# A change to a kernel

A Trainium2 kernel in raw Bass. Each change is traced through the code before it is run; then its result is given, and at the end why.

## The inputs

From the reference program:

~~~python
D_MODEL = 2048
BATCH = 1
SEQ = 256
DEPTH = 2
CHUNK = 64
Q_BLOCK = 128
N_A = DEPTH // 2
N_B = DEPTH - N_A
RWKV_HEAD = 64
RWKV_HEADS = D_MODEL // RWKV_HEAD
DECAY_LORA = max(32, int(round(1.8 * D_MODEL ** 0.5 / 32)) * 32)
AAA_LORA = max(32, int(round(1.8 * D_MODEL ** 0.5 / 32)) * 32)
GN_EPS = 64e-5
DIFF_HEADS = D_MODEL // 256
DIFF_HEAD_DIM = D_MODEL // DIFF_HEADS // 2
SUBLN_EPS = 1e-5
DEEPNORM_ALPHA = (2.0 * DEPTH) ** 0.25
DEEPNORM_BETA = (8.0 * DEPTH) ** -0.25
LN_EPS = 1e-5
DEPTH_2 = 1
N_META = 16
POOL_WIDTH = D_MODEL // 2
POOL_WINDOWS = (2, 4, 8, 16)
N_POOL_GROUPS = len(POOL_WINDOWS)
POOL_GROUP_DIM = POOL_WIDTH // N_POOL_GROUPS
CONV_WIDTH = D_MODEL // 2
CONV_KERNEL = 31
D_FF = 4 * D_MODEL
IN_COLS = POOL_WIDTH + 2 * CONV_WIDTH + 2 * D_MODEL
RMS_EPS = 1e-6
_drawn_inputs = setup_inputs
def setup_inputs(seed=0):
    out = dict(first_inputs(seed))
    for name, value in second_inputs(seed + 1).items():
        if name != "x":
            out[name + "_2"] = value
    return out
def setup_inputs(seed=0):
    import zlib
    import numpy as np
    out = dict(_drawn_inputs(seed))
    spreads = {}
    factors = {'a_mu_lora': 5.28,
     'a_w1': 8.0,
     'a_w2': 8.0,
     'a_k_k': 7.893,
     'a_k_a': 5.662,
     'a_gn_g': 5.921,
     'a_gn_b': 22.965,
     'b_lambda': 8.0,
     'b_subln_g': 7.82,
     'ln_b': 3.906,
     'b_dw_2': 3.358,
     'conv_ln_b_2': 6.52}
    for name, (base, spread) in spreads.items():
        noise = np.random.default_rng([zlib.crc32(name.encode()), seed]).standard_normal(out[name].shape)
        drawn = base * np.exp(spread * noise) if base else spread * noise
        out[name] = __import__('jax').numpy.asarray(drawn.astype(out[name].dtype))
    for name, factor in factors.items():
        out[name] = (out[name] * factor).astype(out[name].dtype)
    return out
~~~

## The kernel

This version passes the check below. Parts that the changes do not touch are left out, as marked.

~~~python
from contextlib import ExitStack
import numpy as np
import concourse.bass as bass
from concourse import mybir
F32 = mybir.dt.float32
F32R = mybir.dt.float32r
ALU = mybir.AluOpType
ACT = mybir.ActivationFunctionType
AX = mybir.AxisListType
P = 128
T = 256
C = 2048
KT = C // P
HEADS, N = 32, 64
CH = 64
# ... lines 16 to 19 left out
RING = 4
SLABS = 8
GW = 512
DECAY = float(np.exp(-0.5))
# ... lines 24 to 27 left out
LAM_INIT = 0.8 - 0.6 * float(np.exp(-0.3))
TAPS = 31
FIRST_HEAD, PER = 9, 6
WINDOWS = (2, 4, 8, 16)
CONST = {}
def constants():
# ... lines 34 to 40 stand in the diff
        parts[f"level{lv}"] = ((s // (2 * m) == t // (2 * m)) & ((s // m) % 2 == 1) & ((t // m) % 2 == 0)) * 1.0
    parts["blocks"] = (s // 16 == np.arange(4)[None, :]) * 1.0
    parts["restart"] = np.tile((np.arange(T)[None, :] % CH != 0) * 1.0, (P, 1))
    parts["ones"] = np.ones((P, P))
    at = 0
    for name, a in parts.items():
        CONST[name] = (at, a.shape[1])
        at += a.shape[1]
    return np.ascontiguousarray(np.concatenate(list(parts.values()), 1).astype(np.float32))
CONSTANTS = constants()
def distances():
    q, k = np.arange(2)[None, :, None] * P + np.arange(P)[:, None, None], np.arange(T)[None, None, :]
    return np.where(k // CH <= q // CH, -np.abs(q - k) * 1.0, -1e30).astype(np.float32)
# ... lines 54 to 68 left out
    def do(self, ins, sig=None):
        sig = sig or self.own
        ins.then_inc(sig.sem, 1)
        sig.n += 1
        self.past.append((sig.sem, sig.n))
    def prev(self, back=1):
        self.eng.wait_ge(*self.past[-back])
def program(nc, ins, out):
    ctx = ExitStack()
    with ctx:
# ... lines 79 to 87 left out
        M = sb("M", [P, KT, N])
        gn_row = sb("gn_row", [P, GW])
        gC = sb("gC", [P, KT, T // CH])
        small = sb("small", [P, 256])
# ... lines 92 to 97 left out
        R = sb("regions", [P, 7, 4096])
        ps = ctx.enter_context(nc.psum_tensor("ps", [P, 8, 512], F32))
        ab_dram = nc.dram_tensor("ab_scratch", [CH, 2, 4, HEADS // 2, N], F32)
        gate_dram = nc.dram_tensor("gate_scratch", [P, KT, T], F32)
        def cs(name):
            return cst[:, CONST[name][0]:CONST[name][0] + CONST[name][1]]
        def ve(name, j=None):
            a, n = VEC[name]
            return vec[:, a:a + n] if j is None else vec[:, a + j:a + j + 1]
        def bank(b, n=1):
            return ps[:, b, :] if n == 1 else ps[:, b:b + n, :].rearrange("p b n -> p (b n)")
        raw_loaded = [sem(f"raw_loaded{q}") for q in range(RING)]
# ... lines 110 to 116 stand in the diff
            sqq_ready sq_free accq_ready tile_mm d_ready sq1_ready
            xh_ready n_hi q4_ready th_ready acc_act
            acc_dve extra_loaded meta_loaded grp_loaded lam_ready lam_exp lam_done sc_mm
            sc_read sc_ready e_ready at_ready att_mm attT_ready o_mm ostd_ready on_ready ot_mm ot_ready zb_ready
# ... lines 121 to 123 left out
        S = {n: sem(n) for n in names}
# ... lines 125 to 165 left out
        rk = [by_two(vtmp[1 + i], 2) for i in range(2)]
        tmpA = [R[:, 6, 1024 * i:1024 * (i + 1)] for i in range(4)]
        w1s = R[:, 6, 0:2 * KT * LORA].rearrange("p (a k n) -> p a k n", a=2, k=KT)
        w2s = R[:, 1, :].rearrange("p (a n) -> p a n", a=2)
        xx, xa = KR[:, :, 0, :], (KR[:, :, 1, :], R[:, 4, :].rearrange("p (k t) -> p k t", k=KT))
        hw = [R[:, 6, 3072 + i * T:3072 + (i + 1) * T] for i in range(2)]
        MIXES = ("mu_k", "mu_r", "mu_v", "mu_g")
# ... lines 173 to 179 stand in the diff
        fold_acc, fold_tmp, cmean, accQ, accS = (r6(256, 512), r6(768, 512), r6(1280, T), r6(1536, T),
                                                        r6(1792, T))
        sq1 = [r6(2048 + T * i, T) for i in range(4)]
        sqq, r2 = (r6(3072, 1024), M[:].rearrange("p k n -> p (k n)")), r6(0, T)
        dsum, lnrow = r6(0, T), r6(128, P)
        dg = r6(768, 512).rearrange("p (b a t) -> p b a t", b=2, a=2)
        mean2, msq2, var2, std2, rstd2, nb2 = (small[:, 240 + 2 * i:242 + 2 * i] for i in range(6))
        q4, q4sq = small[:, 252:254], small[:, 254:256]
        lnc = lambda n: lnv[:, 16 * n:16 * n + 16]
        LN_G, LN_B, POST, GG, BG, GP = (0, 1), (2, 3), 4, 5, 6, 7
        EARLY = 8
        four_t = lambda t_: t_.rearrange("p (k t) -> p k t", t=T)
# ... lines 192 to 197 stand in the diff
        AB, Tm, Yl = [R[:, 1, 3072 * i:3072 * i + 1024] for i in range(2)], R[:, 1, 2048:3072], R[:, 1, 1024:2048]
        blocks = lambda t_: t_.rearrange("p (b s t) -> p b s t", b=4, s=16)
        diag, inv, terms = blocks(Tm), blocks(Yl), R[:, 1, 0:1024]
        packed_ab = Tm.rearrange("p (c q t) -> p c q t", c=4, q=HEADS // 2)
# ... lines 202 to 210 left out
        side = lambda p: slice(N * p, N * p + N)
        gsums, gvars, gstd = small[:, 144:160], small[:, 160:176], small[:, 176:192]
# ... lines 213 to 228 left out
        a5 = lambda at, n: R[:, 5, at:at + n]
# ... lines 230 to 237 left out
        sm = lambda at, n: small[:, 64 + at:64 + at + n]
# ... lines 239 to 272 left out
        def split_hi(act, G, q):
            act.wait_ge(raw_loaded[q % RING], 16 * (2 * G + 1 + q // RING))
            if not (isinstance(G, int) and G == 0 and q < RING):
                act.wait_ge(slab_used, SLABS * G + q - RING + 1)
            nc.scalar.activation(whi[:, q % RING], wraw[:, q % RING], ACT.Copy).then_inc(hi_ready, 1)
        def split_lo(dve, G, q):
            dve.wait_ge(hi_ready, SLABS * G + q + 1)
            nc.vector.tensor_tensor(wlo[:, q % RING], wraw[:, q % RING], whi[:, q % RING].bitcast(F32),
                                    ALU.subtract).then_inc(lo_ready, 1)
        def group_slabs(eng, split, G, hook=None, slabs=SLABS, start=0):
            for u in range(start, slabs):
                g, q = (G, RING + u) if u < RING else (G + 1, u - RING)
                if not isinstance(g, int) or g < GROUPS:
                    split(eng, g, q)
                if hook:
                    hook(u)
        def store_out(eng, tb, c):
            cols = slice(c * GW, (c + 1) * GW)
# ... lines 291 to 293 left out
        def _(sp):
            def load_x(i, k0, k1):
                sp.dma_start(xT[:, k0:k1, :], xT_ap[:, k0:k1, 1:T + 1]).then_inc(S[f"x_loaded{i}"], 16)
            def load_group(G, w, col, first=False, w_rest=None, slabs=range(SLABS)):
                v = w.rearrange("(k p) n -> p k n", p=P)
                for q in slabs:
# ... lines 300 to 304 left out
                    if not (first and q < RING):
                        sp.wait_ge(lo_ready, SLABS * G + q - RING + 1)
# ... lines 307 to 341 left out
        def _(pool):
            def load_gain(n):
                for p in range(2):
                    pool.dma_start(gn_rows[n][side(p)].rearrange("t (i m) -> t i m", m=P),
                                   ins["a_gn_g"][0:1].rearrange("o (i a m) -> o a i m", a=2, m=P)[:, p, 4 * n:4 * n + 4]
                                   .broadcast_to([N, 4, P])).then_inc(S["gain_loaded"], 16)
            load_gain(0)
            pool.wait_ge(S["rk_bc"], 4)
# ... lines 350 to 352 left out
            def load_ab(c):
                for p in range(2):
                    pool.dma_start(AB[c % 2][side(p), :].rearrange("p (q n) -> p q n", n=N), ab_dram[:, p, c]).then_inc(S["ab_loaded"], 16)
# ... lines 356 to 377 left out
            pool.dma_start(lam, ins["b_lambda"][0:1].rearrange("o a n -> o (a n)").broadcast_to([P, 512]).rearrange("p (a n) -> p a n", a=4)).then_inc(S["extra_loaded"], 16)
# ... lines 379 to 381 left out
            pool.dma_start(rowsB[:, 0, :], ins["g_pre_mix_2"][0:1, :].broadcast_to([P, C])).then_inc(S["meta_loaded"], 16)
# ... lines 383 to 386 left out
            pool.dma_start(grow, ins["g_post_mlp_2"][0:1, :].broadcast_to([P, C])).then_inc(S["extra_loaded"], 16)
        @block.tensor
        def _(pe):
            mm = nc.tensor.matmul
# ... lines 391 to 396 left out
            def ws_group(G, outs, n, xh, xl, x_ready=None, hook=None, half_hook=None, slabs=SLABS):
                for q in range(slabs):
                    pe.wait_ge(lo_ready, SLABS * G + q + 1)
# ... lines 400 to 413 left out
            def wm_group(G, outs, xh, xl, first=True, last=True, x_ready=None, k0=0, hook=None, ready=S["xs_ready"]):
                for q in range(SLABS):
                    pe.wait_ge(lo_ready, SLABS * G + q + 1)
                    for kk in range(2):
# ... lines 418 to 420 left out
                        for tb in range(2):
                            c = slice(tb * P, (tb + 1) * P)
# ... lines 423 to 427 left out
            def wm_last(G, outs, xh, xl, k0):
                at = [(q, kk, tb) for q in range(RING) for kk in range(2) for tb in range(2)]
                at += [(q, kk, tb) for tb in range(2) for q in range(RING, SLABS) for kk in range(2)]
                for q, kk, tb in at:
                    if kk == tb == 0:
                        pe.wait_ge(lo_ready, SLABS * G + q + 1)
# ... lines 434 to 438 left out
            ones, one = cs("ones"), cs("ones")[:, 0:1]
            def keep_warm(n, b, lhs=cs("ones"), rhs=cs("ident")):
                for _ in range(n):
                    mm(ps[:, b, 0:P], lhs, rhs, start=True, stop=True)
            block = lambda t_, tb: t_[:, tb * P:(tb + 1) * P]
            def last_group(G, xh, xl, hook, after):
                outs = [ps[:, b, 0:T] for b in (2, 3, 6, 7)]
                ws_group(G, [(o, True) for o in outs], T, xh, xl, hook=hook, slabs=SLABS - 2)
                for b in range(4):
                    c = slice(b * P, (b + 1) * P)
                    for q in (SLABS - 2, SLABS - 1):
                        if b == 0:
                            pe.wait_ge(lo_ready, SLABS * G + q + 1)
# ... lines 452 to 457 left out
            def token_sums(i, centred):
                def after(b):
# ... lines 460 to 463 left out
                    if centred:
                        for tb in range(2):
                            mm(ps[:, 0, tb:tb + 1], block(dsum, tb), one, start=tb == 0, stop=False, skip_group_check=True)
                    for tb in range(2):
                        mm(ps[:, 5, 2 + tb:3 + tb], block(accQ, tb), one, start=tb == 0, stop=False, skip_group_check=True)
                    for tb in range(2):
                        mm(ps[:, 5, 2 + tb:3 + tb], block(sq1[2], tb), one, start=False, stop=False, skip_group_check=True)
                    if centred:
                        pe.wait_ge(S["d_ready"], 4 * i + 4)
                        for tb in range(2):
                            m_ = mm(ps[:, 0, tb:tb + 1], block(H[:, 15, :], tb), one, start=False, stop=True, skip_group_check=True)
                        m_.then_inc(S["stat_mm"], 1)
                    pe.wait_ge(S["sq1_ready"], 4 * i)
                    for tb in range(2):
                        m_ = mm(ps[:, 5, 2 + tb:3 + tb], block(sq1[3], tb), one, start=False, stop=True, skip_group_check=True)
                    m_.then_inc(S["stat_mm"], 1)
                return after
            def mean_of(i):
                def hook(q):
                    if q == 1:
                        pe.wait_ge(S["stat_dve"], BY_DVE[f"fold{i}"])
                        mm(ps[:, 4, 0:T], ones, accS, start=True, stop=True).then_inc(S["stat_mm"], 1)
                return hook
            def spread(i, terms):
                for a_, term in enumerate(terms):
                    pe.wait_ge(S["stat_dve"], BY_DVE[f"{term}{i}"])
                    for tb in range(2):
                        m_ = mm(block(ps[:, SPREAD[a_], :], tb), ones, dg[:, tb, a_, :], start=True, stop=True)
                    m_.then_inc(S["stat_mm"], 1)
            by_chunk = lambda name: lambda k: XS[name] + chunk_of[k] + 1
            def lora_z(h):
                if h < 4:
                    return
                for k in range(4 * (h - 4) // 3, 4 * (h - 3) // 3):
# ... lines 498 to 500 left out
                    for i in range(2):
                        m_ = mm(ps[0:LORA, 6 + i, 0:T], w1s[:, i, k, :], xa[i][:, k, :], start=k == 0, stop=k == KT - 1)
                        m_.then_inc(S["lora_z"], 1)
            def lora_zz(q):
                for n_ in (2 * q - 2, 2 * q - 1):
# ... lines 506 to 513 left out
                    for j in (2 * j2, 2 * j2 + 1):
                        m_ = mm(ps[:, 4 + n_ % 4, (j % 2) * T:(j % 2 + 1) * T], w2s[0:LORA, i, j * P:(j + 1) * P],
                                hw[i][0:LORA, :], start=True, stop=True)
                    m_.then_inc(S["lora_zz"], 1)
            pe.wait_ge(S["warm_ready"], 1)
            keep_warm(28, 7, warm, warm)
            for s in range(4):
                if s >= 2:
# ... lines 522 to 535 stand in the diff
                if s < 2:
                    pe.wait_ge(S["kraw_ready"], 3 + s)
                else:
                    pe.wait_ge(S["acc_free_dve"], s - 1)
# ... lines 540 to 554 stand in the diff
                if g == 0:
# ... lines 556 to 563 stand in the diff
            for s in range(4):
                if s < 2:
                    pe.wait_ge(S["acc_free_dve"], 3 + s)
                else:
                    pe.wait_ge(S["acc_act"], s - 1)
                wm_group(G0["v"] + s, [bank(2 * (s % 2)), bank(2 * (s % 2) + 1)], ahi, alo,
                         x_ready=(lambda k: XS["v"] + k // 2 + 1) if s == 0 else None, hook=rk_hook(s) if s else bc)
            cols = lambda q: slice(q * N, (q + 1) * N)
            def within_tokens(f, o_bank, lhs, rhs, first=True, last=True):
                for i, p in SLOTS:
                    m_ = mm(ps[side(p), o_bank, cols(i)], lhs(f, i, p), rhs(f, i, p), start=first and i == 0, stop=last,
                            skip_group_check=True)
                return m_
            def into_tokens(fs, o_bank, lhs, rhs, first=True, last=True, sig=None):
                for i, p in SLOTS:
                    for f in fs:
                        m_ = mm(ps[side(p), o_bank + f, cols(i)], lhs(f, i, p), rhs(f, i, p), start=first and i == 0, stop=last,
# ... lines 581 to 583 left out
            def into_channels(o_bank, lhs, rhs, first=True, last=True, sig=None):
                for i, p in SLOTS:
                    for f in range(2):
                        m_ = mm(ps[side(f), o_bank + p, cols(i)], lhs(f, i, p), rhs(f, i, p), start=first and i == 0, stop=last,
# ... lines 588 to 590 left out
            flat = lambda t_: lambda f, i, p: t_[side(p), cols(8 * f + i)]
            key = lambda t_, c: lambda f, i, p: t_[side(f), i, c, p, :]
            chan = lambda t_, *at: lambda f, i, p: t_[(side(f), 2 * i + p) + at]
            def level(kind, c, f, lv):
                m_ = (c * 2 + lv - 4) * 2 + f
                ts = slice(c * CH, (c + 1) * CH)
                if kind == "ab":
                    if c > 1:
                        pe.wait_ge(S["ab_ready"], 2 * c - 3 + f)
                    else:
                        pe.wait_ge(S["rk_taken"], 1)
                        pe.wait_ge(S["bcm_ready"], 4)
                    into_tokens((f,), AB_BANK[c], key(Bc, c), chan(KR, 0, ts), sig=S["ab_mm"])
                if kind == "gather":
                    pe.wait_ge(S["ab_ready"], 6)
                    pe.wait_ge(S["ab_packed"], 4)
                    for t in range(16):
                        for p in range(2):
                            m_ = mm(ps[side(p), 6 + t // 8, cols(t % 8)], packed_ab[side(p)].rearrange("p c q t -> p (c q) t")[:, :, t],
                                    cs("ident64")[side(p), :], start=True, stop=True)
                    m_.then_inc(S["blocks_mm"], 1)
                if kind == "scatter":
                    pe.wait_ge(S["inv_ready"], 1)
                    pe.wait_ge(S["blocks_ready"], 1)
                    for t in range(16):
                        for p in range(2):
                            m_ = mm(ps[side(p), 6 + t // 8, cols(t % 8)], inv[side(p)].rearrange("p b s t -> p (b s) t")[:, :, t],
                                    cs("ident64")[side(p), :], start=True, stop=True)
# ... lines 619 to 647 left out
            for it in range(4):
                ts = slice(it * CH, (it + 1) * CH)
                am = lambda a_: lambda f, i, p: AM[side(p), 8 * f + i, a_, :]
                state = lambda f, i, p: M[side(f), 2 * i + p, :]
                value = lambda f, i, p: V[side(p), it, i, cols(f)]
                tok = lambda a_: lambda f, i, p: BKt[side(p), a_, i, cols(f)]
                def turn(t_, o_bank):
                    for i in range(KT // 2):
                        m_ = nc.tensor.transpose(ps[:, o_bank + i // 4, (i % 4) * P:(i % 4 + 1) * P], t_[:, i, it].rearrange("p a t -> p (a t)"), cs("ident"))
# ... lines 657 to 659 left out
                for n_ in range(2):
# ... lines 661 to 666 left out
                    for i, p in SLOTS[8 * n_:8 * n_ + 8]:
                        for f in range(2):
                            m_ = mm(ps[side(p), 2 + 2 * n_ + f, (i % 4) * P:(i % 4 + 1) * P].rearrange("p (a t) -> p a t", a=2),
                                    Kc[side(f), i, it, p, :], KR[side(f), 2 * i + p, :, ts], start=True, stop=True)
# ... lines 671 to 719 left out
            def lnv_turn(q):
                if q == 3:
                    pe.wait_ge(S["row_loaded"], 80)
                    nc.tensor.transpose(ps[:, 6, 0:80], lnrow[0:80, :], cs("ident")[0:80, 0:80]).then_inc(S["stat_mm"], 1)
# ... lines 724 to 789 left out
                            m_ = nc.tensor.transpose(ps[:, 6, n_ * P:(n_ + 1) * P], attn[:, n_ * P:(n_ + 1) * P], cs("ident"))
# ... lines 791 to 916 left out
                            m_ = nc.tensor.transpose(block(ps[:, 4 + 2 * (c % 2) + tb, :], k % 4), block(H[:, k, :], tb), cs("ident"))
                    m_.then_inc(S["stat_mm"], 1)
            for half in range(2):
# ... lines 920 to 932 left out
                def down_pair(i, s, parts):
# ... lines 934 to 936 left out
                        for part in parts:
# ... lines 938 to 947 left out
        def _(act):
            a = nc.scalar.activation
            st = Steps(act, S["act_step"])
            sig = {k: Signal(v) for k, v in S.items()}
            act.dma_start(vec[:, 0:HEAD_VEC], ins["vectors"][:, 0:HEAD_VEC]).then_inc(S["vec_loaded"], 16)
            def part(stage, u):
                if stage:
                    act.wait_ge(S["xs_ready"], SLABS * stage + max(u - 1, 0))
                for k in (2 * u, 2 * u + 1):
                    if stage == 0 and k in (0, 2, 4, 8):
                        act.wait_ge(S[f"x_loaded{(0, 2, 4, 8).index(k)}"], 16)
                    st.do(a(mixed(stage, k), xT[:, k, :], ACT.Copy, scale=rest(MIXES[stage], k)), sig["xp_ready"] if k % 2 else None)
            def mix_hi(stage, u):
                act.wait_ge(S["xm_ready"], SLABS * stage + u + 1)
                st.do(a(ahi[:, 2 * u:2 * u + 2, 0:T], mixed_pair(stage, u), ACT.Copy), sig["xa_hi"])
# ... lines 963 to 973 left out
            for u in range(RING):
                part(0, u + 1)
                split_hi(act, 0, u)
# ... lines 977 to 1001 left out
            for s in range(4):
                G = G0["k"] + s
                mix_r = next_mix(1, s)
                group_slabs(act, split_hi, G, (first_group, lora_loads, sigmoids, lambda u: (sigmoids(8 + u), mix_r(u)))[s]
                            if s != 2 else lambda u: (sigmoids(u), mix_r(u)))
                act.wait_ge(slab_used, SLABS * (G + 1))
                for i in range(2):
                    st.do(a(as_tiles(Kc[:, 2 * s + i]), in_tiles(four_t(bank(2 * (s % 2) + i))), ACT.Copy),
                          sig["kraw_ready"] if i else None)
                if s == 1:
                    act.wait_ge(S["lora_z"], 2 * KT)
                    st.do(a(hw[0][0:LORA, :], ps[0:LORA, 6, 0:T], ACT.Tanh), sig["lora_h"])
                    st.do(a(hw[1][0:LORA, :], ps[0:LORA, 7, 0:T], ACT.Copy), sig["lora_h"])
            act.wait_ge(S["dec_done"], 1)
            st.do(a(gC[:], KR[:, :, 1, CH - 1::CH], ACT.Exp, scale=-DECAY))
            def key_part(t):
# ... lines 1018 to 1020 left out
                j4 = slice(4 * g, 4 * g + 4)
                cum = KR[:, j4, 1, :]
                if w == 0:
                    if g:
                        act.wait_ge(S["kp_dve"], 2 * g - 1)
                    for i in range(2):
                        st.do(a(as_tiles(by_two(tmpA[2], 2)[:, i]), in_tiles(cum[:, 2 * i:2 * i + 2, :]), ACT.Exp, scale=DECAY),
# ... lines 1028 to 1030 left out
                if w == 2:
                    if g:
                        act.wait_ge(S["kp_dve"], 2 * g)
                    for b in range(4):
                        st.do(a(tile_of(by_two(tmpA[3], 2), b), tile_of(Bc, 4 * g + b), ACT.Identity, scale=ve("k_a", 4 * g + b),
                                bias=ka1[:, 4 * g + b:4 * g + b + 1]), sig["kp_act"] if b == 3 else None)
                if w == 3:
                    if g:
                        act.wait_ge(S["ss_done"], g)
                    for b in range(4):
                        st.do(a(chunks(tmpA[1][:, b * T:(b + 1) * T]), tile_of(Kc, 4 * g + b), ACT.Square, scale=ve("k_k", 4 * g + b)),
                              sig["sq_ready"] if b == 3 else None)
# ... lines 1043 to 1053 stand in the diff
                    key_part(8 * s + u)
# ... lines 1055 to 1073 stand in the diff
                                ps[side(c % 2), 2 * (s % 2) + c // 2, :].rearrange("t (i a m) -> t i a m", i=2, a=2)[:, :, p], ACT.Copy),
                              sig["acc_act"] if c == 3 and p else None)
            def bonus(c, h0, h1):
                if c == 0 and h0 == 0:
# ... lines 1078 to 1080 left out
                for h in range(h0, h1):
                    i, f = divmod(h, 2)
                    at = KT * c + h
                    st.do(a(bonus_of(c)[:, h * N:(h + 1) * N], V[:, c, i, f * N:(f + 1) * N], ACT.Identity, scale=rk_sums[:, at:at + 1],
                            bias=v_mean[:, at:at + 1]),
                          sig["bonus_ready"] if h == HEADS // 2 - 1 else None)
            def take_ab(c):
                if c == 0:
                    act.wait_ge(S["xs_ready"], XS["z"])
                for f in range(2):
                    act.wait_ge(S["ab_mm"], 2 * c + f + 1)
                    st.do(a(TTs[:, c, f * GW:(f + 1) * GW], bank(AB_BANK[c] + f), ACT.Copy, scale=-1.0), sig["ab_ready"])
            def store_ab(c):
                act.wait_ge(S["ab_ready"], 2 * c + 2)
                for p in range(2):
                    act.dma_start(ab_dram[:, p, c], TTs[side(p), c, :].rearrange("p (q n) -> p q n", n=N)).then_inc(S["ab_stored"], 16)
            def take_blocks():
                act.wait_ge(S["blocks_mm"], 1)
                st.do(a(diag.rearrange("p b s t -> p (b s) t"), bank(6, 2).rearrange("p (t s) -> p s t", t=16), ACT.Copy), sig["blocks_ready"])
            def place_blocks():
                act.wait_ge(S["blocks_mm"], 2)
                act.wait_ge(S["ab_stored"], 128)
                for b in range(4):
                    st.do(a(TTs.rearrange("p c (q n) -> p (c q) n", n=N)[:, :, 16 * b:16 * b + 16], bank(6, 2).rearrange("p (t h) -> p h t", t=16),
                            ACT.Copy, scale=cs("blocks")[:, b:b + 1]), sig["blocks_ready"])
# ... lines 1106 to 1117 left out
            for s in range(4):
                G = G0["g"] + s
                group_slabs(act, split_hi, G, g_hook(s))
                act.wait_ge(slab_used, SLABS * (G + 1))
# ... lines 1122 to 1128 left out
            def gn_sqrt(i, h0=0, h1=16):
# ... lines 1130 to 1132 left out
                st.do(a(gstd[:, h0:h1], gvars[:, h0:h1], ACT.Sqrt), sig["gn_std"])
            for it in range(4):
                for u in range(4 if it < 3 else 0):
# ... lines 1136 to 1138 left out
                    st.do(a(BKt[:, u // 2, 4 * (u % 2):4 * (u % 2) + 4, :], bank(u).rearrange("p (i m) -> p i m", i=4), ACT.Copy), sig["tok_ready"])
# ... lines 1140 to 1143 left out
                for f in range(2):
                    act.wait_ge(S["w_mm"], 2 * it + f + 1)
                    st.do(a(Wt[:, f * GW:(f + 1) * GW], bank(f), ACT.Copy), sig["w_sb"])
                if it:
                    gn_sqrt(it - 1)
                for f in range(2):
                    act.wait_ge(S["u_mm"], 2 * it + f + 1)
                    st.do(a(U[:, f * GW:(f + 1) * GW], bank(2 + f), ACT.Copy, scale=-1.0), sig["u_sb"])
                    if it == 3 and f == 0:
                        bonus(3, 10, 13)
                for f in range(2):
                    act.wait_ge(S["y_mm"], 2 * it + f + 1)
                    st.do(a(Yn[:, it, :].rearrange("p (i f n) -> p i f n", f=2, n=N)[:, :, f, :],
                            bank(4 + f).rearrange("p (i n) -> p i n", n=N), ACT.Copy), sig["y_sb"])
# ... lines 1158 to 1160 left out
            def z_hi(j2):
                act.wait_ge(S["z_f"], j2 + 1)
                st.do(a(ahi[:, 2 * j2:2 * j2 + 2, 0:T], zt[j2 % 4].rearrange("p (b t) -> p b t", b=2), ACT.Copy), sig["z_hi"])
            for j2 in range(7):
# ... lines 1165 to 1167 left out
                if 3 <= j2 < 6:
                    split_hi(act, G0["wout"], j2 + 1)
            z_hi(7)
            split_hi(act, G0["wout"], 7)
            def mean_hook(i):
                def hook(u):
                    if u == 0:
                        act.wait_ge(S["stat_mm"], MM[f"mean{i}"])
                        st.do(a(cmean, ps[:, 4, 0:T], ACT.Copy, scale=1.0 / (12 * P)), sig["stat_act"])
# ... lines 1177 to 1266 left out
            def evac_stage(name, n, evac, hook=None, start=0):
                for s in range(n):
                    G = G0[name] + s
                    group_slabs(act, split_hi, G, (lambda u, s=s: hook(8 * s + u)) if hook else None, start=start if s == 0 else 0)
                    act.wait_ge(slab_used, SLABS * (G + 1))
# ... lines 1272 to 1317 left out
            def four_hi(src_, k0, c, ready, n, done, G):
                act.wait_ge(ready, n)
                act.wait_ge(slab_used, SLABS * G + (k0 + 4 * c) // 2 + 2)
# ... lines 1321 to 1464 left out
            def residual(t):
# ... lines 1466 to 1469 left out
                if t in (42, 46, 50, 54):
                    c = (t - 42) // 4
                    act.wait_ge(S["stat_mm"], MM[f"turn{c}"])
                    st.do(a(Htok[:, :, c * GW:(c + 1) * GW], ps[:, 4 + 2 * (c % 2):6 + 2 * (c % 2), :], ACT.Copy), sig["th_ready"])
            for half in range(2):
                evac_stage(f"up{half}", 8, lambda s: up_evac(half, s), None if half else residual, start=0 if half else 4)
                for s in range(8):
                    group_slabs(act, split_hi, G0[f"down{half}"] + s, squared(s // 2 - 1) if half and s >= 2 and s % 2 else None)
            for tb in range(2):
# ... lines 1479 to 1482 left out
                st.do(a(rstd_[:, tb:tb + 1], rsm[:, tb:tb + 1], ACT.Sqrt, bias=eps6), sig["sstd"])
# ... lines 1484 to 1486 left out
        def _(dve):
            tt, ts_, stt = nc.vector.tensor_tensor, nc.vector.tensor_scalar, nc.vector.scalar_tensor_tensor
            st = Steps(dve, S["dve_step"])
# ... lines 1490 to 1492 left out
            st.do(ts_(lnv[:, 0:64], vec[:, 0:64], -1.0, 1.0, ALU.mult, ALU.add), sig["rest_ready"])
            st.do(ts_(ka1, ve("k_a"), -1.0, 1.0, ALU.mult, ALU.add))
# ... lines 1495 to 1501 left out
            def mix_lo(stage, u):
                k2 = slice(2 * u, 2 * u + 2)
# ... lines 1504 to 1523 left out
            def first_group(u):
# ... lines 1525 to 1529 left out
                k4 = slice(4 * u - 16, 4 * u - 12)
                if u == RING:
                    st.do(ts_(xx[:, :, 0:1], xT[:, :, 0:1], -1.0, None, ALU.mult))
# ... lines 1533 to 1536 left out
            def scans(u):
                if u < 3 or u > 6:
                    return
                for j in range(4 * u - 12, 4 * u - 8):
                    dve.wait_ge(S["lora_s1"], j + 1)
                    st.do(nc.vector.tensor_tensor_scan(KR[:, j, 1, :], cs("restart"), KR[:, j, 0, :], 0.0, ALU.mult, ALU.add),
                          sig["dec_done"] if j == KT - 1 else None)
            for s in range(4):
# ... lines 1545 to 1547 left out
                group_slabs(dve, split_lo, G0["k"] + s,
                            (first_group, lambda u: lora_in(2 * u + 6, 2 * u + 7) if u < 5 else None, lambda u: (scans(u), mix_r(u)), mix_r)[s])
            def key_part(t):
# ... lines 1551 to 1553 left out
                j4 = slice(4 * g, 4 * g + 4)
                keys = R[:, 5, 1024 * g:1024 * (g + 1)]
                st.prev()
                if w == 0:
                    dve.wait_ge(S["kp_act"], 3 * g + 1)
                    st.do(tt(tmpA[0], keys, tmpA[2], ALU.mult), sig["kp_dve"])
# ... lines 1560 to 1565 left out
                if w == 2:
                    dve.wait_ge(S["lora_s1"], 2 * KT)
                    dve.wait_ge(S["kp_act"], 3 * g + 3)
                    for j in range(4 * g, 4 * g + 4):
                        st.do(stt(tile_of(Bc, j), tile_of(Bc, j), ve("k_k", j), tile_of(by_two(tmpA[0], 2), j % 4), ALU.mult, ALU.mult))
                if w == 3:
                    dve.wait_ge(S["sq_ready"], g + 1)
                    st.do(tt(keys, tmpA[3], tmpA[0], ALU.mult), sig["kp_dve"])
            def r_hook(s):
                mix_v = next_mix(2, s)
                def hook(u):
                    key_part(8 * s + u)
# ... lines 1578 to 1586 stand in the diff
                j4 = slice(4 * s, 4 * s + 4)
                dve.wait_ge(slab_used, SLABS * (G0["r"] + s + 1))
                dve.wait_ge(S["gi_ready"], s + 1)
                st.do(tt(KR[:, j4, 1, :], KR[:, j4, 1, :], ps[:, 2 * (s % 2):2 * (s % 2) + 2, :].rearrange("p b (c t) -> p (b c) t", c=2), ALU.mult),
# ... lines 1591 to 1598 stand in the diff
                          sig["bcm_ready"] if i else None)
            def rk_terms(s):
                if s >= 2:
                    dve.wait_ge(S["rk_bc"], s - 1)
                for b in range(4):
                    st.do(stt(tile_of(rk[s % 2], b), tile_of(Kc, 4 * s + b), ve("r_k", 4 * s + b), chunks(KR[:, 4 * s + b, 1, :]),
                              ALU.mult, ALU.mult), sig["rk_ready"] if b == 3 else None)
            def v_hook(s):
                mix_g = next_mix(3, s)
                def hook(u):
                    if s == 0 and u in (2, 4, 6):
                        unit_keys(u // 2 - 1)
                    if s == 1 and u == 0:
                        unit_keys(3)
                    if u == 1:
# ... lines 1614 to 1620 stand in the diff
                group_slabs(dve, split_lo, G0["v"] + s, v_hook(s))
            def heads(t_, h=16):
                return t_.rearrange("p (h n) -> p h n", h=h)
            def y_of(i):
                return heads(Yn[:, i, :])
            def gn_variance(i, n_=0, h0=0, h1=16):
# ... lines 1627 to 1635 left out
                st.do(ts_(gvar, gvar, 1.0 / N, GN_EPS, ALU.mult, ALU.add), sig["gn_var"])
            def gn_part2(i, n_=0, h0=0, h1=16):
                dve.wait_ge(S["gn_std"], i + n_ + 1)
                st.prev()
                st.do(nc.vector.reciprocal(gsums[:, h0:h1], gstd[:, h0:h1]))
                st.prev()
                y = y_of(i)[:, h0:h1, :]
                st.do(tt(y, y, gsums[:, h0:h1].unsqueeze(2).broadcast_to([P, h1 - h0, N]), ALU.mult))
                st.prev()
                dve.wait_ge(S["gain_loaded"], 64)
                for n in range(h0 // 8, (h1 + 7) // 8):
                    at, end = max(h0, 8 * n), min(h1, 8 * n + 8)
                    y_ = y_of(i)[:, at:end, :]
                    st.do(tt(y_, y_, heads(gn_rows[n], 8)[:, at - 8 * n:end - 8 * n, :], ALU.mult))
# ... lines 1650 to 1652 left out
            def pack_ab(c):
                dve.wait_ge(S["ab_ready"], 2 * c + 2)
                for b in range(4):
                    x_, w_ = heads(TTs[:, c, :])[:, :, 16 * b:16 * b + 16], cs("blocks")[:, b:b + 1]
# ... lines 1657 to 1659 left out
                    else:
                        st.do(ts_(packed_ab[:, c], x_, w_, None, ALU.mult))
            def centre_values(s):
                dve.wait_ge(S["acc_act"], s + 1)
                v_ = V[:, :, 2 * s:2 * s + 2, :].rearrange("p c i (f n) -> p c (i f) n", n=N)
# ... lines 1665 to 1667 left out
                st.do(ts_(mean, mean, 1.0 / N, None, ALU.mult))
                st.prev()
                st.do(tt(v_, v_, mean.unsqueeze(3).broadcast_to([P, 4, 4, N]), ALU.subtract), sig["v_centred"])
                if s == 3:
                    st.prev()
                    st.do(tt(v_mean, v_mean, rk_sums, ALU.mult), sig["v_centred"])
            def substitute(t):
# ... lines 1675 to 1679 left out
                st.do(tt(prod, inv[:, :, 0:t, 0:t], diag[:, :, 0:t, t].unsqueeze(2).broadcast_to([P, 4, t, t]), ALU.mult))
                st.prev()
                st.do(nc.vector.tensor_reduce(inv[:, :, 0:t, t], prod, AX.X, ALU.add), sig["inv_ready"] if t == 15 else None)
            def first_turn(c, f):
                fs = slice(f * GW, (f + 1) * GW)
# ... lines 1685 to 1689 left out
            def level(kind, c, f, lv):
                m_ = (c * 2 + lv - 4) * 2 + f
                fs = slice(f * GW, (f + 1) * GW)
                if kind == "y":
# ... lines 1694 to 1698 left out
                    st.do(tt(heads(Yl[:, fs], 8), heads(bank(4 + f), 8), cs(f"level{lv}").unsqueeze(1).broadcast_to([P, 8, CH]), ALU.mult),
# ... lines 1700 to 1723 left out
            for s in range(4):
                group_slabs(dve, split_lo, G0["g"] + s, g_hook(s))
            def state(it):
                for p in range(2):
# ... lines 1728 to 1733 left out
                    st.do(tt(new, add, gC[:, p::2, it].unsqueeze(2).broadcast_to([P, 8, N]), ALU.mult), sig["m_sb"])
# ... lines 1735 to 2193 left out
            for half in range(2):
# ... lines 2195 to 2198 left out
                for s in range(4):
                    for part in range(2):
                        G = G0[f"down{half}"] + 2 * s + part
# ... lines 2202 to 2204 left out
                    dve.wait_ge(slab_used, SLABS * (G + 1))
# ... lines 2206 to 2262 left out
~~~

## The check

Each version is built for the chip and then run in the instruction-level simulator with its race detector on. The run must end, and the outputs must be finite and agree with the reference within bounds. A version can fail by a data race, a semaphore race, a deadlock, NaN or inf, wrong values, a read of memory that it has not written, or a refusal by the build. The simulator fills memory that was never written with NaN and refuses most reads of bytes that still belong to an earlier tile. The race detector takes semaphore waits and drains, with what follows from them, as order. Queue order serves between TensorE's matmuls and transposes, except in the row-tile case below; on another engine it does not order a compute instruction's write after an earlier compute instruction's read, whatever the distance. It also counts as data races, when nothing orders them, two engines on one PSUM bank and 32-partition quadrant, reads included; two matmuls from different row tiles of one tiling mode into one bank and quadrant; and two Pool instructions in which different Q7 cores both read or both write the same 16 partitions, the cores being counted from each operand's start partition. A wait on an engine's compute instruction covers its earlier compute instructions. Most reads of SBUF or PSUM bytes last written under another tensor's name are refused, padding included.

## Change 1, to the kernel above

~~~diff
--- before.py
+++ after.py
@@ -34,7 +34,8 @@
     p = np.arange(P)
     s, t = (p % CH)[:, None], np.arange(CH)[None, :]
     parts = {"ident": np.eye(P), "ident64": (s == t) * 1.0}
-    parts["sel2"] = (p[:, None] // N == np.arange(2)[None, :]) * 1.0
+    parts["sel2"] = (p[:, None] // N == np.arange(32)[None, :]) * 1.0
+    parts["spread"] = (p[:, None] % 32 == p[None, :] // N) * 1.0
     parts["causal"] = np.concatenate([(s < t), (s <= t)], 1) * 1.0
     for lv in (4, 5):
         m = 1 << lv
@@ -110,7 +111,7 @@
         hi_ready, lo_ready, slab_used = sem("hi_ready"), sem("lo_ready"), sem("slab_used")
         names = """vec_loaded params_loaded x_loaded0 x_loaded1 x_loaded2 x_loaded3 w1_loaded lora_loaded rest_ready xp_ready
             xm_ready xa_ready xa_hi xs_ready lora_z lora_h lora_zz lora_s1 dec_done kraw_ready kp_act kp_dve acc_free_dve
-            act_step dve_step gi_ready ss_done sq_ready rn_ready rnr_ready rnx_ready rnx_bc bcm_ready rk_ready rk_bc rk_taken gain_loaded
+            act_step dve_step gi_ready ss_done sq_ready rn_ready rnr_ready rnx_bc bcm_ready rk_ready rk_bc rk_taken gain_loaded
             bonus_ready late_loaded0 late_loaded1 silu_ready gate_stored ab_mm ab_ready ab_stored ab_loaded ab_packed inv_ready inv_ones v_centred ks_fixed blocks_mm blocks_ready am_mm am_ready first_mm state_mm tok_mm tok_ready lv_y lv_ysb lv_z
             lv_m lv_t gn_var gn_std warm_ready w_mm w_sb u_mm u_sb y_mm y_sb m_mm m_sb yn_ready zt_mm z_f
             z_hi row_loaded out_stored x_reloaded stat_mm stat_act stat_dve
@@ -173,7 +174,8 @@
         rest = lambda mu, k: lnv[:, VEC[mu][0] + k:VEC[mu][0] + k + 1]
         HEAD_VEC = VEC["w_dw"][0]
         rk_sums, v_mean = small[:, 0:64], lnv[:, 64:128]
-        rn, ka1 = small[:, 0:64].rearrange("p (b h) -> p b h", b=2), small[:, 128:144]
+        rn, ka1 = tmpA[1].rearrange("p (g t) -> p g t", g=4), small[:, 128:144]
+        rn_sums = ps[:, 6:8, :].rearrange("p a (g t) -> p (a g) t", g=2)
         H = R[:, 4, :].rearrange("p (k t) -> p k t", k=KT)
         xre = R[:, 5, :].rearrange("p (k t) -> p k t", k=KT)
         r6 = lambda at, n: R[:, 6, at:at + n]
@@ -192,6 +194,8 @@
         gate_at = [four_t(R[:, 0, 0:EARLY * T]), four_t(R[:, 2, 0:(KT - EARLY) * T])]
         late = lambda at, j: at[j // EARLY][:, j % EARLY:j % EARLY + 2, :].rearrange("p k t -> p (k t)")
         zt = [R[:, 3, 512 * i:512 * (i + 1)] for i in range(4)]
+        def rn_halves(i):
+            return ps[:, 4:8, i * T:(i + 1) * T]
         def wk(at, n):
             return work[:, at:at + n]
         TTs = R[:, 0, :].rearrange("p (c n) -> p c n", c=4)
@@ -522,14 +526,13 @@
                     pe.wait_ge(S["kraw_ready"], s - 1)
                 ws_group(G0["k"] + s, packed(2 * (s % 2)), T, ahi, alo, (lambda k: k // 2 + 1) if s == 0 else None,
                          {2: lora_zz, 3: lambda q: lora_zz(8 + q)}.get(s), lora_z if s == 1 else None)
+            row4 = lambda b: slice(32 * b, 32 * b + 32)
             def ss(t):
                 for g, at in enumerate(SS_AT):
                     if t == at:
                         pe.wait_ge(S["sq_ready"], g + 1)
                         for b in range(4):
-                            for tb in range(2):
-                                m_ = mm(ps[:, 6, tb * HEADS + 8 * g + 2 * b:][:, 0:2],
-                                        tmpA[1][:, b * T + tb * P:b * T + (tb + 1) * P], cs("sel2"), start=True, stop=True)
+                            m_ = mm(rn_sums[row4(b), g, :], cs("sel2"), tmpA[1][:, b * T:(b + 1) * T], start=True, stop=True)
                         m_.then_inc(S["ss_done"], 1)
             pe.wait_ge(S["params_loaded"], 32)
             for s in range(4):
@@ -540,15 +543,14 @@
                 ws_group(G0["r"] + s, packed(2 * (s % 2)), T, ahi, alo, (lambda k: XS["r"] + k // 2 + 1) if s == 0 else None,
                          lambda q, s=s: ss(8 * s + q))
             def bc(q):
-                if q % 2:
-                    g = q // 2
-                    pe.wait_ge(S["rnx_ready"], g + 1)
-                    if g >= 2:
-                        pe.wait_ge(S["bcm_ready"], g - 1)
-                    for b in range(4):
-                        for tb in range(2):
-                            m_ = nc.tensor.transpose(ps[:, 4 + 2 * (g % 2) + b // 2, (b % 2) * T + tb * P:][:, 0:P],
-                                                     tmpA[g][:, (tb * 4 + b) * P:(tb * 4 + b + 1) * P], cs("ident"))
+                if q in (1, 5):
+                    if q == 1:
+                        pe.wait_ge(S["rnr_ready"], 1)
+                    else:
+                        pe.wait_ge(S["bcm_ready"], 2)
+                    for i in range(2):
+                        for b in range(4):
+                            m_ = mm(rn_halves(i)[:, b, :], cs("spread")[row4(b), :], rn[row4(b), q // 4 * 2 + i, :], start=True, stop=True)
                     m_.then_inc(S["rnx_bc"], 1)
             def rk_products(g):
                 pe.wait_ge(S["rk_ready"], g + 1)
@@ -556,8 +558,10 @@
                     pe.wait_ge(S["bcm_ready"], 4)
                 for c in range(4):
                     for i in range(2):
-                        at = 2 * (KT // 2 * c + 2 * g + i)
-                        m_ = mm(ps[:, 6, at:at + 2], rk[g % 2][:, i, c].rearrange("p a t -> p (a t)"), cs("sel2"), start=True, stop=True)
+                        at = KT // 2 * c + 2 * g + i
+                        for h in range(2):
+                            for a in range(2):
+                                m_ = mm(ps[side(a), 6 + h, at:at + 1], rk[g % 2][side(h), i, c, a, :], ones[side(h), 0:1], start=True, stop=True)
                 m_.then_inc(S["rk_bc"], 1)
             def rk_hook(s):
                 return lambda q: rk_products(s - 1) if q == 2 else rk_products(3) if (s, q) == (3, 5) else None
@@ -1043,11 +1047,6 @@
                 if w == 4:
                     act.wait_ge(S["kp_act"], 3 * g + 2)
                     st.do(a(cum, cum, ACT.Exp, scale=-DECAY), sig["gi_ready"])
-            def spread_rn(g):
-                if g == 0:
-                    act.wait_ge(S["rnr_ready"], 1)
-                st.do(a(tmpA[g].rearrange("p (b h n) -> p b h n", b=2, h=8),
-                        rn[:, :, 8 * g:8 * g + 8].unsqueeze(3).broadcast_to([P, 2, 8, N]), ACT.Copy), sig["rnx_ready"])
             def r_hook(s):
                 mix_v = next_mix(2, s)
                 def hook(u):
@@ -1055,19 +1054,17 @@
                     mix_v(u)
                     if (s, u) == (2, 5):
                         act.wait_ge(S["ss_done"], 4)
-                        st.do(a(small[:, 0:64], ps[:, 6, 0:64], ACT.Sqrt), sig["rn_ready"])
-                    if (s, u) == (2, 7):
-                        spread_rn(0)
+                        st.do(a(rn, rn_sums, ACT.Sqrt), sig["rn_ready"])
                 return hook
             for s in range(4):
                 group_slabs(act, split_hi, G0["r"] + s, r_hook(s))
             for s in range(4):
                 G = G0["v"] + s
                 mix_g = next_mix(3, s)
-                group_slabs(act, split_hi, G, (lambda u: spread_rn(u + 1) if u < 3 else None) if s == 0 else mix_g)
+                group_slabs(act, split_hi, G, None if s == 0 else mix_g)
                 act.wait_ge(slab_used, SLABS * (G + 1))
                 if s == 0:
-                    act.wait_ge(S["rnx_bc"], 4)
+                    act.wait_ge(S["rnx_bc"], 2)
                 for c in range(4):
                     for p in range(2):
                         st.do(a(V[side(p), c, 2 * s:2 * s + 2, :],
@@ -1578,9 +1575,9 @@
                     mix_v(u)
                     if (s, u) == (2, 6):
                         dve.wait_ge(S["rn_ready"], 1)
-                        st.do(ts_(small[:, 0:64], small[:, 0:64], 1e-12, None, ALU.max))
+                        st.do(ts_(rn, rn, 1e-12, None, ALU.max))
                         st.prev()
-                        st.do(nc.vector.reciprocal(small[:, 0:64], small[:, 0:64]), sig["rnr_ready"])
+                        st.do(nc.vector.reciprocal(rn, rn), sig["rnr_ready"])
                 return hook
             for s in range(4):
                 group_slabs(dve, split_lo, G0["r"] + s, r_hook(s))
@@ -1591,8 +1588,8 @@
                       sig["acc_free_dve"])
             def unit_keys(g):
                 j4 = slice(4 * g, 4 * g + 4)
-                dve.wait_ge(S["rnx_bc"], g + 1)
-                bcst = ps[:, 4 + 2 * (g % 2):6 + 2 * (g % 2), :].rearrange("p b (c t) -> p (b c) t", c=2)
+                dve.wait_ge(S["rnx_bc"], g // 2 + 1)
+                bcst = rn_halves(g % 2)
                 st.do(tt(KR[:, j4, 0, :], KR[:, j4, 0, :], bcst, ALU.mult))
                 for i in range(2):
                     st.do(tt(as_tiles(Bc[:, 2 * g + i]), as_tiles(Bc[:, 2 * g + i]), in_tiles(bcst[:, 2 * i:2 * i + 2, :]), ALU.mult),
@@ -1614,7 +1611,7 @@
                         rk_terms(s)
                     if (s, u) == (3, 6):
                         dve.wait_ge(S["rk_bc"], 4)
-                        st.do(nc.vector.tensor_copy(rk_sums, ps[:, 6, 0:64]), sig["rk_taken"])
+                        st.do(nc.vector.tensor_copy(rk_sums.rearrange("p (n h) -> p h n", h=2), ps[:, 6:8, 0:32]), sig["rk_taken"])
                     mix_g(u)
                 return hook
             for s in range(4):
~~~

### Trace

1. The hunks, in order.
- Constants: `sel2` grows from 2 to 32 columns, and `spread` adds 128.
- Names: `rnx_ready` goes.
- Views: `rn` moves from `small[:, 0:64]` to `tmpA[1]` as [128, 4, 256]. `rn_sums` is banks 6 and 7 as [128, 4, 256]. `rn_halves(i)` is half i of banks 4 to 7.
- `ss`: four matmuls per group into 32-partition strips of banks 6/7.
- `bc`: acts at q = 1 and 5 with K=32 matmuls into banks 4 to 7.
- `rk_products`: 64x64 tiles into banks 6 and 7.
- ACT: `spread_rn` goes, the Sqrt covers `rn_sums`, and the wait becomes `rnx_bc` 2.
- DVE: max and reciprocal run on `rn`, `unit_keys` waits for `g // 2 + 1`, and `rk_sums` is gathered from two banks.

2. Constants. Growth is 30 + 128 = 158 fp32, or 632 bytes per partition. `CONST` offsets come from the array shapes, so `cs` follows them. The declaration of `cst` is left out, as are other tensor sizes, so no total can be formed. PE waits `params_loaded` 32 before the r groups, where both constants are first used.

3. `ss`, g = 0, b = 0: lhsT `sel2` is [128, 32], rhs is `tmpA[1][:, 0:256]`, and the output is partitions 0-31 of bank 6, columns 0-255. Column 0 of `sel2` selects channels 0-63 and column 1 selects 64-127; columns 2-31 are zero. For g = 3, b = 3, the output is partitions 96-127 of bank 7, columns 256-511. Four strips times four groups fill every element of `rn_sums`, so the Sqrt meets no unwritten PSUM. Each product is complete in one matmul, so clearing the bits of a bank x quadrant does not change earlier data; the Trainium skill's PSUM page says `first_mm` clears bits, not data. Start partitions 0/32/64/96 are legal column tiles by the TensorE page.

4. Bank 7 is new for `ss`. Could a LoRA result still be read there? `lora_zz` wrote banks 4 to 7 in k groups 2 and 3, and the ACT hooks of those groups run `sigmoids`. The squares that raise `sq_ready` are issued by ACT in the r stage, after those hooks. `pe.wait_ge(S["sq_ready"], g + 1)` covers the earlier ACT reads. The r groups themselves write through `packed(2 * (s % 2))`, in banks 0 to 3.

5. Does `rn` in `tmpA[1]` destroy squares still needed? At (2, 5) ACT waits `ss_done` 4, so PE has read all four groups. Only w == 3 writes squares there in the printed lines, and `sq_ready` 4 must precede `ss_done` 4, so the last square is already past. Later writes to that region before the v stage would have to be in left-out lines (the mixing buffers). Old code kept live data in `tmpA[1]` up to `ss_done` 4 and again from v, u = 0; the new span bridges r groups 2 and 3. No printed writer falls in the gap.

6. Sqrt, max and reciprocal. ACT raises `rn_ready`, DVE waits for it, `st.prev()` separates max from reciprocal, and the latter raises `rnr_ready`. Rows 32b+2 to 32b+31 hold 0, then 1e-12, then 1e12: finite. The spread multiplies them by zero, giving 0.

7. `bc(1)`: `q // 4 * 2 + i` gives groups 0 and 1. `bc(5)` gives 2 and 3. For b, lhsT is `spread[32b:32b+32, :]` and rhs is `rn[32b:32b+32, g, :]`, so output channel m takes row 32b + m // 64. That is head m // 64 of tile 4g + b, the wanted norm, and token order is unchanged. Four different row tiles run: do any share a bank? b writes only bank 4 + b, for both halves. Banks 4, 5, 6 and 7 each see one row tile. The `rnr_ready` wait also puts the Sqrt's read of banks 6 and 7 before this overwrite.

8. `unit_keys(0)` and `(1)` wait for `rnx_bc` 1, raised after both halves are complete. `bc(5)` waits `bcm_ready` 2, and each call raises it once, at i = 1; that covers DVE's earlier reads of both halves. `unit_keys(2)` and `(3)` wait for 2. The operand is [128, 4, 256] like `KR[:, j4, 0, :]`, and `in_tiles` already takes strided slices of `cum`.

9. Can `bc(5)` deadlock? `bcm_ready` 2 comes from DVE at v group 0, u = 4. Its slab split needs ACT's split of slab 0 of the next group, which waits `slab_used` 8G + 5. PE reaching hook q = 5 has issued slabs 0 to 4, which is exactly enough even if the hook precedes slab 5's matmuls. DVE at u = 2 needs `rnx_bc` 1, issued at q = 1. The u = 6 wait for `rnx_bc` 2 lies after u = 4. ACT does not wait inside this group's hooks, so it feeds the splits. The chain advances.

10. ACT's wait before V evacuation is now 2, which is the final count: two calls, one increment each. PE's last read of `rn` therefore precedes V, wherever V lies. A wait left at 4 would have hung; none is printed.

11. `rk_products`. For g = 0, c = 0, i = 0 the column is 0; for g = 3, c = 3, i = 1 it is 24 + 6 + 1 = 31. Inputs on `side(h)` give row tile h, and the target is bank 6 + h. Column tile a lands on `side(a)`. Do both row tiles meet in one bank? No, h fixes the bank. All 128 partitions of columns 0-31 in both banks are written. The old index was 2 * at + h; the copy `p (n h) -> p h n` puts bank h, column n at 2n + h, the same place.

12. Bank 7 against `unit_keys(3)`: `rk_products(0)` comes at v group 1, q = 2, and the printed `bcm_ready` 4 wait closes it. It also orders the K=32 row tiles of `bc(5)` before these. DVE reads both banks only after `rk_bc` 4, and the first AB matmuls wait `rk_taken` 1.

13. `rk_terms` could be written from v group 0, u = 1, while `rn` is live. The layout of `vtmp` is left out; the old code kept `tmpA[1]` live over the same hooks until its transposes, so that lifetime is not longer on this side. `rk` reuse still waits `rk_bc` s - 1.

14. Forecast: no fault follows from the printed lines. The riskiest new access is the row-tiled spread into banks 4 to 7, closed by `ps[:, 4:8, ...]` with one bank per b and by `pe.wait_ge(S["bcm_ready"], 2)`. What remains uncertain is the unseen space total and any hidden writer of `tmpA[1]` in late r groups. A pass is expected.

Verdict before the run: it passes the check (chance of passing: 80 in 100).

### Result

The version passed the check. It also gave the right result on a Trainium2 chip.

## Why change 1 passed

A near version failed with a data race:

~~~text
PsumBankConflict: PSUM bank conflict (core 0): DVE READ(ps) and the earlier PE WRITE(ps) both use PSUM bank 4, partitions 0-31, and nothing orders them: the earlier instruction is PE instruction #1697 and engine DVE is only synchronized with PE instructions through #1684.
Prior Instruction I-3515 :  PE Matmult out=[dt.float32@ps_set+2304:[[4096, 128], [1, 256]]] in=[dt.float32@regions_set+25856:[[28672, 32], [1, 256]], dt.float32@cst_set+224:[[996, 32], [1, 128]]] start_tensor_calc=True stop_tensor_calc=True tile_size=(32, 128) tile_position=(0, 0) 
[cut]
~~~

From that version to this one:

~~~diff
--- before.py
+++ after.py
@@ -544,12 +544,12 @@
                          lambda q, s=s: ss(8 * s + q))
             def bc(q):
-                if q % 2:
-                    g = q // 2
-                    if g == 0:
+                if q in (1, 5):
+                    if q == 1:
                         pe.wait_ge(S["rnr_ready"], 1)
-                    if g >= 2:
-                        pe.wait_ge(S["bcm_ready"], g - 1)
-                    for b in range(4):
-                        m_ = mm(rn_halves(g % 2)[:, b, :], cs("spread")[row4(b), :], rn[row4(b), g, :], start=True, stop=True)
+                    else:
+                        pe.wait_ge(S["bcm_ready"], 2)
+                    for i in range(2):
+                        for b in range(4):
+                            m_ = mm(rn_halves(i)[:, b, :], cs("spread")[row4(b), :], rn[row4(b), q // 4 * 2 + i, :], start=True, stop=True)
                     m_.then_inc(S["rnx_bc"], 1)
             def rk_products(g):
@@ -1065,5 +1065,5 @@
                 act.wait_ge(slab_used, SLABS * (G + 1))
                 if s == 0:
-                    act.wait_ge(S["rnx_bc"], 4)
+                    act.wait_ge(S["rnx_bc"], 2)
                 for c in range(4):
                     for p in range(2):
@@ -1589,5 +1589,5 @@
             def unit_keys(g):
                 j4 = slice(4 * g, 4 * g + 4)
-                dve.wait_ge(S["rnx_bc"], g + 1)
+                dve.wait_ge(S["rnx_bc"], g // 2 + 1)
                 bcst = rn_halves(g % 2)
                 st.do(tt(KR[:, j4, 0, :], KR[:, j4, 0, :], bcst, ALU.mult))
~~~

The fragile place is the norm broadcast. `rn_halves(i)` is `ps[:, 4:8, i * T:(i + 1) * T]`, so both halves lie in the same four banks, 4 to 7, and separate columns do not separate accesses. The check's rule, also in the Trainium skill's PSUM page, is that two engines must be ordered per bank and 32-partition quadrant.

Here `bc(1)` writes both halves and only then does `m_.then_inc(S["rnx_bc"], 1)`. `unit_keys(0)` and `unit_keys(1)` wait for 1, so no broadcast write is outstanding when DVE reads. `bc(5)` waits for `bcm_ready` 2, raised once per `unit_keys` call, before it overwrites. `unit_keys(2)` and `(3)` wait for 2.

The near version incremented after each group, and DVE waited for `g + 1`. The message's output 2304 is 4·512 + 256: bank 4, half 1. Its moving operand 25856 is 6·4096 + 1024 + 256, which is group 1 of `rn`. That is the second group's first matmul, which had no wait of its own. The DVE read is likely in `unit_keys(0)`, released by `rnx_bc` 1 and reading half 0 of the same bank. The message names no DVE instruction.

The trace in hindsight. The forecast was right. Steps 7 and 8 decided it: "raised after both halves are complete" and the `bcm_ready` 2 wait before group 2's writes are what the near version lacked (it waited for 1 there, and for 2 only before group 3), though step 8 never says that the halves share banks. Step 2 is wrong in a detail: only `sel2` is first used in the r groups; `spread` is first used by `bc` in v group 0, which the same `params_loaded` wait covers. Step 13 is false: "that lifetime is not longer". Old `tmpA[1]` was last read by the transposes at q = 3; new `rn` is read until `bc(5)`, so it lives longer. Steps 4 and 5 rest partly on left-out lines (the `sigmoids` body, other writers of `tmpA[1]`), and step 13 guesses at `vtmp`. The pass settles the space total, and no race or wrong value came from a hidden writer of `tmpA[1]`; the chip result was right too.

To carry over. When a change packs two buffers that used separate PSUM banks into column halves of the same banks, check that every write to either half is ordered against the other engine's reads of both, and that the semaphore counts follow the new batching.
